# A change to a kernel

A Trainium2 kernel in Tile. Each change is traced through the code before it is run; then its result is given, and at the end why.

## The inputs

From the reference program:

~~~python
D_MODEL = 1024
BATCH = 1
SEQ = 2048
DEPTH = 1
CTX_LEN = 256
GRID_W = 64
D_MIX = D_MODEL
D_S5 = D_MIX // 2
D_HY = D_MIX - D_S5
S5_GROUP = 16
S5_GROUPS = D_S5 // S5_GROUP
S5_STATE = 64
S5_DT_MIN = 1e-3
S5_DT_MAX = 1e-1
HY_ORDER = 2
HY_BANDS = 16
HY_EMB = 1 + 2 * HY_BANDS
HY_FILTER_HIDDEN = 64
HY_DECAY_TARGET = 1e-2
HY_FAST_DECAY = 0.3
HY_SLOW_DECAY = 1.5
SHORT_CONV = 3
D_FF = 4 * D_MODEL
N_MOD = 6
POS_BASE = 10000.0
EPS = 1e-6
kernel_name = "hymba_s5_hyena_prefix_dit_block"
_first_inputs = setup_inputs
_narrow_inputs = setup_inputs
~~~

The reference program's inputs, by name, type and shape:

~~~text
x: float32 [1, 2048, 1024]
c: float32 [1, 1024]
ctx: float32 [1, 256, 1024]
c_ctx: float32 [1024]
ada_w: float32 [1, 1024, 6144]
ada_b: float32 [1, 6144]
norm1_g: float32 [1, 1024]
w_in: float32 [1, 1024, 2048]
s5_a_re: float32 [1, 2, 32, 64]
s5_a_im: float32 [1, 2, 32, 64]
s5_log_step: float32 [1, 2, 32]
s5_b_re: float32 [1, 2, 32, 64, 16]
s5_b_im: float32 [1, 2, 32, 64, 16]
s5_c_re: float32 [1, 2, 32, 16, 64]
s5_c_im: float32 [1, 2, 32, 16, 64]
s5_d: float32 [1, 512]
s5_glu_w: float32 [1, 512, 1024]
s5_glu_b: float32 [1, 1024]
hy_conv_w: float32 [1, 3, 1536]
hy_conv_b: float32 [1, 1536]
hy_f_w1: float32 [1, 33, 64]
hy_f_b1: float32 [1, 64]
hy_f_w2: float32 [1, 64, 64]
hy_f_b2: float32 [1, 64]
hy_f_freq: float32 [1, 64]
hy_f_w3: float32 [1, 64, 2048]
hy_decay: float32 [1, 2, 512]
hy_bias: float32 [1, 2, 512]
mix_g_s5: float32 [1, 512]
mix_g_hy: float32 [1, 512]
w_out: float32 [1, 1024, 1024]
norm2_g: float32 [1, 1024]
mlp_w1: float32 [1, 1024, 4096]
mlp_w2: float32 [1, 4096, 1024]
final_g: float32 [1024]
~~~

## The kernel

This version passes the check below. Parts that the changes do not touch are left out, as marked.

~~~python
import math
from contextlib import ExitStack
import numpy as np
import concourse.bass as bass
import concourse.tile as tile
from concourse import mybir
F32 = mybir.dt.float32
F32R = mybir.dt.float32r
I32 = mybir.dt.int32
AF = mybir.ActivationFunctionType
ALU = mybir.AluOpType
ADD, SUB, MUL, MAX, MIN = ALU.add, ALU.subtract, ALU.mult, ALU.max, ALU.min
SEQ, D, CTX, DFF = 2048, 1024, 256, 4096
NT = 16
HP = 0
ZP = -2000
ZSH = 0.8
HSH = 1.0
S5S = 0.85
WM = 1
FP = 0
FSH = 1.0
NS = 50
XB = 2
VB = 2
ASH = 0.9
OWP = 0
S5P = 0
AP = -2000
POOL_GP = 2
SWS = 0.8
SWP = 0
CWB = 2
MAGIC = 12582912.0
# ... lines 35 to 39 left out
PI_CLAMP = 3.1415925
TWO_PI = 2 * PI_CLAMP
def _tables():
# ... lines 43 to 47 left out
    def enc(p):
        ang = (p[:, None].astype(f) * omega[None, :]).astype(np.float64)
        return np.concatenate([np.sin(ang), np.cos(ang)], axis=-1).astype(f)
    c["posrow"] = np.tile(enc(np.arange(32)), (4, 1))
# ... lines 52 to 67 left out
    N = 4096
    k1 = np.arange(32)
    def st1(n1v, kk):
        th = 2 * np.pi * ((n1v * kk) % 64) / 64
        return np.cos(th), -np.sin(th)
    def rows(n1v):
        o = np.zeros((2, 32))
        for kk in k1:
            re, im = st1(n1v, kk)
            o[0, kk] = re
            o[1, kk] = im if kk else st1(n1v, 32)[0]
        return o
# ... lines 80 to 85 left out
    d1 = np.zeros((2, 2, 2, 32, 2, 2, 32))
# ... lines 87 to 136 left out
    return c
def dap(t, off, dims):
    return bass.AP(tensor=t.tensor, offset=t.offset + off, ap=dims)
class Build:
    def __init__(self, nc, tc, es, I, out, dbg=None, stop=None):
        self.nc, self.tc, self.es, self.I, self.out = nc, tc, es, I, out
        self.dbg = dbg or {}
        self.stop = stop
        self.const = es.enter_context(tc.tile_pool(name="const", bufs=1))
        self.dram = es.enter_context(tc.tile_pool(name="dram", bufs=1, space=bass.MemoryType.DRAM))
    def banks(self, name, **tags):
        assert sum(tags.values()) <= 8
        pool = self.tc.tile_pool(name=name, bufs=1, space=bass.MemoryType.PSUM, reuse_waits="tile")
        self.tags = tags
        return pool
    def ps(self, tag, cols=512):
        return self.psum.tile([128, 512], F32, tag=tag, name=tag, bufs=self.tags[tag])[:, 0:cols]
    def load(self, out, in_):
        self.nc.sync.dma_start(out=out, in_=in_)
    def split(self, h, l, src, leng=None):
        nc = self.nc
        nc.scalar.copy(out=h, in_=src)
        (leng or nc.gpsimd).tensor_tensor(out=l, in0=src, in1=h.bitcast(F32), op=SUB)
    def mm3(self, out, ah, al, bh, bl, start, stop):
        mm = self.nc.tensor.matmul
        mm(out=out, lhsT=ah, rhs=bh, start=start, stop=False)
        mm(out=out, lhsT=ah, rhs=bl, start=False, stop=False)
        mm(out=out, lhsT=al, rhs=bh, start=False, stop=stop)
    def token_rows(self, t, jj):
        return dap(t, jj * D, [[16 * D, 4], [64 * D, 32], [1, D]])
    def columns(self, pool, rows):
        nc, n = self.nc, sum(c for _, c in rows)
        R = pool.tile([n, 128], F32, name="R")
        r = 0
        for nm, c in rows:
            self.load(R[r:r + c, :], dap(self.I[nm], 0, [[128, c], [1, 128]]))
            r += c
        return R
    def turned(self, R, n):
        nc = self.nc
        p = self.ps("tr")
        nc.tensor.transpose(p[:, 0:n], R, self.ident[0:n, 0:n])
        col = self.const.tile([128, n], F32, name="col")
        nc.vector.tensor_copy(out=col, in_=p[:, 0:n])
        return col
    def setup(self):
        nc, I, const = self.nc, self.I, self.const
        R = self.columns(const, [("c", 8), ("c_ctx", 8)])
        self.ident = const.tile([128, 128], F32, name="ident")
        self.load(self.ident, I["ident"])
        th = const.tile([16, 128], F32, name="th")
        nc.scalar.activation(out=th, in_=R, func=AF.Tanh, scale=0.5)
        nc.vector.scalar_tensor_tensor(out=th, in0=th, scalar=1.0, in1=R, op0=ADD, op1=MUL)
        nc.vector.tensor_scalar(out=th, in0=th, scalar1=0.5, scalar2=None, op0=MUL)
        p = self.ps("tr")
        nc.tensor.transpose(p[:, 0:16], th, self.ident[0:16, 0:16])
        self.cc = const.tile([128, 8, 2], F32, name="cc")
        nc.vector.tensor_copy(out=self.cc.rearrange("p k v -> p v k"),
                              in_=p[:, 0:16].rearrange("p (v k) -> p v k", v=2))
    def setup_rest(self):
        nc, I, const = self.nc, self.I, self.const
        self.ones = const.tile([128, 128], F32, name="ones")
        nc.vector.memset(self.ones, 1.0)
        self.mhalf = const.tile([128, 1], F32, name="mhalf")
        nc.vector.memset(self.mhalf, -0.5)
        R = self.columns(const, [("norm1_g", 8), ("norm2_g", 8), ("mix_g_s5", 4), ("mix_g_hy", 4), ("s5_glu_b", 8),
                                 ("ada_b", 48)])
        self.col = self.turned(R, 80)
    def setup_last(self):
        I, const = self.I, self.const
        self.posrow = const.tile([128, 512], F32, name="posrow")
        self.load(self.posrow, I["posrow"])
        self.s1 = const.tile([128, 2, 128], F32, name="s1")
        self.load(self.s1, I["s1"])
        self.fin = const.tile([128, 2, 128], F32, name="fin")
        self.load(self.fin, I["fin"])
    def ada_first(self, pool):
        nc, I = self.nc, self.I
        mod = self.const.tile([128, 2, 16], F32, name="mod1")
        self.gs1 = self.const.tile([128, 2, 8], F32, name="gs1")
        for hf in range(2):
            hs = slice(8 * hf, 8 * hf + 8)
            pp = [self.ps("u") for _ in range(2)]
            for k in range(8):
                t = pool.tile([128, 1024], F32, tag="ada", name="ada", bufs=3)
                self.load(t, I["ada_w"][0, k * 128:(k + 1) * 128, 1024 * hf:1024 * hf + 1024])
                for n in range(2):
                    nc.tensor.matmul(out=pp[n][0:2], lhsT=self.cc[:, k, :], rhs=t[:, n * 512:n * 512 + 512],
                                     start=(k == 0), stop=(k == 7))
            row = pool.tile([2, 1024], F32, tag="row", name="row", bufs=1)
            for n in range(2):
                nc.scalar.copy(out=row[:, n * 512:n * 512 + 512], in_=pp[n][0:2])
            p = self.ps("tr")
            for m in range(8):
                nc.tensor.transpose(p[:, 2 * m:2 * m + 2], row[:, m * 128:m * 128 + 128], self.ident[0:2, 0:2])
            for v in range(2):
                nc.vector.tensor_tensor(out=mod[:, v, hs], in0=p[:, v:16:2], in1=self.col[:, 32 + 8 * hf:40 + 8 * hf],
                                        op=ADD)
                if hf:
                    nc.vector.scalar_tensor_tensor(out=self.gs1[:, v], in0=mod[:, v, hs], scalar=1.0,
                                                   in1=self.col[:, 0:8], op0=ADD, op1=MUL)
        self.shift1 = mod[:, :, 0:8]
    def ada_rest(self, pool):
        nc, I = self.nc, self.I
        self.SGATE = self.dram.tile([2, 1024], F32, name="SGATE")
        mod = self.const.tile([128, 16], F32, name="mod2")
        for blk in range(4):
            acc = pool.tile([128, 1024], F32, tag="aacc", name="aacc", bufs=1)
            for k in range(8):
                t = pool.tile([128, 1024], F32, tag="ada", name="ada", bufs=2)
                self.load(t, I["ada_w"][0, k * 128:(k + 1) * 128, 1024 * (blk + 2):1024 * (blk + 3)])
                if k == 0:
                    nc.vector.tensor_scalar(out=acc, in0=t, scalar1=self.cc[:, k, 0:1], scalar2=None, op0=MUL)
                else:
                    nc.vector.scalar_tensor_tensor(out=acc, in0=t, scalar=self.cc[:, k, 0:1], in1=acc,
                                                   op0=MUL, op1=ADD)
                yield
            if blk in (0, 3):
                row = pool.tile([1, 1024], F32, tag="ada", name="grow", bufs=2)
                self.load(row, dap(I["ada_b"], 1024 * (blk + 2), [[1024, 1], [1, 1024]]))
                for n in range(2):
                    ns = slice(n * 512, n * 512 + 512)
                    p = self.ps("s5")
                    nc.tensor.matmul(out=p[0:1], lhsT=self.ones[:, 0:1], rhs=acc[:, ns], start=True, stop=True)
                    nc.vector.tensor_tensor(out=row[:, ns], in0=p[0:1], in1=row[:, ns], op=ADD)
                self.load(self.SGATE[blk // 3:blk // 3 + 1], row)
            else:
                o = 8 * (blk - 1)
                p = self.ps("s5")
                for m in range(8):
                    nc.tensor.matmul(out=p[:, m:m + 1], lhsT=acc[:, m * 128:128 + m * 128],
                                     rhs=self.ones[:, 0:1], start=True, stop=True)
                nc.vector.tensor_tensor(out=mod[:, o:o + 8], in0=p[:, 0:8], in1=self.col[:, 56 + o:64 + o], op=ADD)
        self.shift2 = mod[:, 0:8]
        self.gs2 = self.const.tile([128, 8], F32, name="gs2")
        nc.vector.scalar_tensor_tensor(out=self.gs2, in0=mod[:, 8:16], scalar=1.0, in1=self.col[:, 8:16],
                                       op0=ADD, op1=MUL)
    def gates(self):
        self.gate1, self.gate2 = [self.late.tile([128, 1024], F32, name=f"gate{i}") for i in range(2)]
        for i, g in enumerate((self.gate1, self.gate2)):
            self.load(g, dap(self.SGATE, 1024 * i, [[0, 128], [1, 1024]]))
    def sin_reduced(self, pool, out_list, psum, bt, ft):
        nc = self.nc
        x = pool.tile([128, 512], F32, tag="f", name="sx", bufs=3)
        k = pool.tile([128, 512], F32, tag="fk", name="sk", bufs=1)
        nc.scalar.activation(out=x, in_=psum, func=AF.Identity, scale=ft, bias=bt)
        nc.vector.tensor_scalar(out=k, in0=x, scalar1=MAGIC, scalar2=None, op0=ADD)
        nc.vector.scalar_tensor_tensor(out=x, in0=k, scalar=MAGIC, in1=x, op0=SUB, op1=SUB)
        for dst, sl, view in out_list:
            nc.scalar.activation(out=dst, in_=view(x[sl]), func=AF.Sin, scale=-TWO_PI)
    def filters(self, pool):
        nc, I = self.nc, self.I
        w1 = pool.tile([66, 128], F32, name="w1")
        w2 = pool.tile([128, 128], F32, name="w2")
# ... lines 291 to 294 left out
        R = pool.tile([3, 2, 64], F32, name="v3")
# ... lines 296 to 298 left out
        for blk in range(4):
            emb = pool.tile([66, 512], F32, tag=("fe", "win")[blk // 3], name="emb", bufs=3 - blk // 3)
# ... lines 301 to 305 left out
        vt = pool.tile([128, 3], F32, name="vt")
        nc.vector.tensor_scalar(out=vt[:, 0:1], in0=v3[:, 0:1], scalar1=1.0 / (2 * math.pi), scalar2=None, op0=MUL)
        nc.vector.tensor_scalar(out=vt[:, 1:3], in0=v3[:, 1:3], scalar1=vt[:, 0:1], scalar2=None, op0=MUL)
        hb = pool.tile([128, 32, 128], F32, name="hb")
        nc.gpsimd.memset(hb[0:64, :, 64:128], 0.0)
        nc.gpsimd.memset(hb[64:128, :, 0:64], 0.0)
        for blk in range(4):
            if blk:
                self.load(embs[blk], I["emb"][:, blk * 512:blk * 512 + 512])
            p = self.ps("sn")
            nc.tensor.matmul(out=p, lhsT=w1, rhs=embs[blk], start=True, stop=True)
            h1 = pool.tile([128, 512], F32, tag="win", name="h1", bufs=2)
            self.sin_reduced(pool, [(h1, slice(0, 128), lambda a: a)], p, vt[:, 1:2], vt[:, 0:1])
            p = self.ps("sn")
            nc.tensor.matmul(out=p, lhsT=w2, rhs=h1, start=True, stop=True)
            vw = lambda a: a.rearrange("p (q m) -> p q m", m=64)
            self.sin_reduced(pool, [(hb[0:64, blk * 8:blk * 8 + 8, 0:64], slice(0, 64), vw),
                                    (hb[64:128, blk * 8:blk * 8 + 8, 64:128], slice(64, 128), vw)],
                             p, vt[:, 2:3], vt[:, 0:1])
            if blk == 0:
                nc.vector.memset(hb[64:128, 0, 64:65], 0.0)
        w3 = pool.tile([128, 2, 512], F32, name="w3")
        for d in range(2):
            self.load(w3[64 * d:64 * d + 64], dap(I["hy_f_w3"], d * 512, [[2048, 64], [1024, 2], [1, 512]]))
        dec = pool.tile([128, 2, 512], F32, name="dec")
        self.load(dec, dap(I["hy_decay"], 0, [[0, 128], [512, 2], [1, 512]]))
        nc.vector.scalar_tensor_tensor(out=dec.rearrange("p a b -> p (a b)"), in0=dec.rearrange("p a b -> p (a b)"),
                                       scalar=-1.0, in1=dec.rearrange("p a b -> p (a b)"), op0=MUL, op1=MAX)
        tneg = pool.tile([128, 32], F32, name="tneg")
        self.load(tneg, I["tneg"])
        d1 = pool.tile([128, 2, 128], F32, name="d1")
        self.load(d1, I["d1"])
        yield
        self.SF = []
        for o in range(2):
            SF = self.dram.tile([4, 32, 32, 512], F32, name=f"SF{o}")
            self.SF.append(SF)
            SFw = SF.rearrange("a k q c -> (a k) q c")
            for q in range(32):
                p = self.ps(("f1", "sn")[q % 2])
                nc.tensor.matmul(out=p, lhsT=hb[:, q, :], rhs=w3[:, o, :], start=True, stop=True)
                win = pool.tile([128, 512], F32, tag="win", name="win", bufs=2)
                nc.scalar.activation(out=win, in_=dec[:, o, :], func=AF.Exp, scale=tneg[:, q:q + 1])
                f = pool.tile([128, 512], F32, tag="f", name="f", bufs=3)
                nc.vector.tensor_tensor(out=f, in0=p, in1=win, op=MUL)
                if q == 0:
                    brow = pool.tile([1, 512], F32, tag="fk", name="brow", bufs=1)
                    self.load(brow, dap(I["hy_bias"], 512 * o, [[512, 1], [1, 512]]))
                    nc.vector.tensor_tensor(out=f[0:1, :], in0=f[0:1, :], in1=brow, op=ADD)
                p2 = self.ps(("f2", "u")[q % 2 if 32 * o + q < NS else 0])
                nc.tensor.matmul(out=p2, lhsT=d1[:, 0 if q == 0 else 1, :], rhs=f, start=True, stop=True)
                e = pool.tile([128, 512], F32, tag="fe", name="fe", bufs=3)
                nc.scalar.copy(out=e, in_=p2)
                self.load(SFw[:, q, :], e)
                yield
    def rstd(self, pool, ssq, n):
        nc = self.nc
        r = pool.tile([128, 1], F32, tag="rstd", name="rstd")
        nc.vector.tensor_scalar(out=r, in0=ssq, scalar1=1.0 / n, scalar2=1e-6, op0=MUL, op1=ADD)
        nc.gpsimd.tensor_tensor(out=r, in0=r, in1=self.mhalf, op=ALU.pow)
        return r
    def h_tile(self, pool, jj):
        nc = self.nc
        xt = pool.tile([128, 1024], F32, tag="xt", name="xt", bufs=self.xbufs)
        self.load(xt, self.token_rows(self.I["x"], jj))
        pc = pool.tile([128, 512], F32, tag="pc", name="pc")
        self.load(pc, dap(self.I["poscol"], jj * 512, [[16 * 512, 4], [0, 32], [1, 512]]))
        nc.gpsimd.tensor_tensor(out=xt[:, 0:512], in0=xt[:, 0:512], in1=self.posrow, op=ADD)
        nc.gpsimd.tensor_tensor(out=xt[:, 512:1024], in0=xt[:, 512:1024], in1=pc, op=ADD)
        return xt
    def normT(self, pool, xt, gs, sh, xs=None):
        nc = self.nc
        v = pool.tile([128, 8, 128], F32, tag="v", name="v", bufs=self.vbufs)
        ss = pool.tile([128, 1], F32, tag="ssq", name="ssq")
# ... lines 380 to 393 left out
    def proj_buffers(self):
        dram = self.dram
        self.SHN = dram.tile([NT, 128, 8, 128], F32, name="SHN")
        self.SG = [dram.tile([NT, 128, 512], F32, name=f"SG{o}") for o in range(2)]
        self.SA = [dram.tile([4, 32, 32, 512], F32, name=f"SA{o}") for o in range(2)]
        self.SU = dram.tile([512, 8, 288], F32, name="SU")
        self.SHALO = dram.tile([6, 128, 512], F32, name="SHALO")
        self.zrow = self.I["zrow"]
    def wblock(self, pool, blk, rpool):
        nc = self.nc
        hs, ls = [], []
        for k in range(8):
            raw = rpool.tile([128, 512], F32, tag="raw", name="raw", bufs=2)
            self.load(raw, self.I["w_in"][0, k * 128:k * 128 + 128, blk * 512:blk * 512 + 512])
            h = pool.tile([128, 512], F32R, tag="wh", name="wh", bufs=8)
            l = pool.tile([128, 512], F32R, tag="wl", name="wl", bufs=8)
            self.split(h, l, raw, leng=(nc.gpsimd, nc.vector)[k % 2])
            hs.append(h)
            ls.append(l)
        return hs, ls
    def cwblock(self, pool, blk):
        cw = pool.tile([128, 4, 512], F32, tag="cw", name="cw", bufs=CWB)
        self.load(cw[:, 0:3, :], dap(self.I["hy_conv_w"], blk * 512, [[0, 128], [1536, 3], [1, 512]]))
        self.load(cw[:, 3, :], dap(self.I["hy_conv_b"], blk * 512, [[0, 128], [1, 512]]))
        return cw
    def newHT(self, pool, n, bufs=2):
        return [pool.tile([128, 8, n], F32R, tag="hth", name="hth", bufs=bufs),
                pool.tile([128, 8, n], F32R, tag="htl", name="htl", bufs=bufs)]
    def splitHT(self, HT, c, v):
        sl = slice(c * 128, c * 128 + 128)
        for e, ks in ((self.nc.vector, slice(0, 4)), (self.nc.gpsimd, slice(4, 8))):
            self.split(HT[0][:, ks, sl], HT[1][:, ks, sl], v[:, ks], leng=e)
    def u_pass(self, pool, WU):
        nc, I = self.nc, self.I
        def proj(W, HT, m):
            p = self.ps("u", 256)
            sl = slice(m * 128, m * 128 + 128)
            for k in range(8):
                self.mm3(p, W[0][k][:, sl], W[1][k][:, sl], HT[0][:, k, :], HT[1][:, k, :], k == 0, k == 7)
            return p
        def umm(HT, dst):
            for m in range(4):
                p = proj(WU, HT, m)
                e = pool.tile([128, 256], F32, tag="ue", name="ue")
                nc.scalar.copy(out=e, in_=p)
                dst(m, e)
        def prep1(g):
            HT = self.newHT(pool, 256)
            for c in range(2):
                jj = 2 * g + c
                xt = self.h_tile(pool, jj)
                v = self.normT(pool, xt, self.gs1[:, 0], self.shift1[:, 0])
                self.load(self.SHN[jj], v)
                self.splitHT(HT, c, v)
            return HT
        def prepc():
            HT = self.newHT(pool, 256)
            for s in range(2):
                xt = pool.tile([128, 1024], F32, tag="xt", name="xt", bufs=self.xbufs)
                self.load(xt, dap(I["ctx"], s * 4 * D, [[D, 4], [8 * D, 32], [1, D]]))
                v = self.normT(pool, xt, self.gs1[:, 1], self.shift1[:, 1])
                self.splitHT(HT, s, v)
            return HT
        nxt = prep1(0)
        for g in range(8):
            HT = nxt
            nxt = prep1(g + 1) if g < 7 else prepc()
            h, j = divmod(2 * g, 8)
            def store(m, e):
                self.load(self.SU[m * 128:m * 128 + 128, j:j + 2, 32 + 128 * h:160 + 128 * h],
                          e.rearrange("p (j t) -> p j t", j=2))
# ... lines 465 to 467 left out
    def z_pass(self, pool, blks):
# ... lines 469 to 471 left out
        def finish(blk, jj, m2):
            s = st[blk].pop(("s", jj))
            o = pool.tile([128, 512], F32, tag="zo", name="zo", bufs=1)
            nc.vector.tensor_tensor(out=o, in0=s, in1=m2, op=ADD)
            if blk == 0:
                self.stage1(pool, o, jj, self.SA[0], ("pk", "pu"))
            else:
                self.load(self.SG[blk - 1][jj], o)
        def zconv(blk, jj, p):
            d = st[blk]
            m = []
            for i in range(3):
                late = i == 2 and jj == NT - 1
                t = pool.tile([128, 512], F32, tag="m2l" if late else f"m{i}", name=f"m{i}",
# ... lines 486 to 490 left out
            s = pool.tile([128, 512], F32, tag="s15" if last else "s", name="s", bufs=1 if last else 2)
# ... lines 492 to 508 left out
        def halo(blk, i, m):
            self.load(self.SHALO[2 * blk + i], m)
            sh = pool.tile([128, 512], F32, tag=f"sh{i}", name="sh", bufs=1)
            if i == 0:
                self.load(sh[32:128], self.SHALO[2 * blk, 0:96])
                self.load(sh[1:32], self.SHALO[2 * blk, 96:127])
                self.load(sh[0:1], self.zrow)
            else:
                self.load(sh[0:96], self.SHALO[2 * blk + 1, 32:128])
                self.load(sh[96:127], self.SHALO[2 * blk + 1, 1:32])
                self.load(sh[127:128], self.zrow)
            return sh
        def prep(jj):
            HT = self.newHT(pool, 128)
            v = pool.tile([128, 8, 128], F32, tag="v", name="v", bufs=1)
            self.load(v, self.SHN[jj])
            self.splitHT(HT, 0, v)
            return HT
        steps = [(blk, jj) for blk, _ in blks for jj in [NT - 1] + list(range(NT - 1))]
        makers = dict(blks)
        HT = prep(NT - 1)
        for i, (blk, jj) in enumerate(steps):
            if blk not in cw:
                cw[blk] = self.cwblock(pool, blk)
                W = makers[blk]()
# ... lines 534 to 539 left out
    def stage1(self, pool, u, jj, SA, tags):
        nc = self.nc
        SAw = SA.rearrange("a k q c -> (a k) q c")
        for b in range(2):
            p = self.ps(tags[b])
            nc.tensor.matmul(out=p, lhsT=self.s1[:, b, :], rhs=u, start=True, stop=True)
            e = pool.tile([128, 512], F32, tag="be", name="s1e", bufs=3)
            nc.scalar.copy(out=e, in_=p)
            self.load(SAw[:, 16 * b + jj, :], e)
    def conv_spectral(self, pool, o):
        nc, I = self.nc, self.I
        SB = self.dram.tile([4, 32, 32, 512], F32, name=f"SB{o}")
        SBw = SB.rearrange("a q k c -> (a q) k c")
        for k1 in range(32):
            fg = pool.tile([128, 256], F32, tag="fg", name="fg", bufs=3)
            self.load(fg, I["fg"][k1])
            a = pool.tile([128, 512], F32, tag="af", name="af", bufs=3)
            self.load(a, self.SF[o][:, k1])
            u = pool.tile([128, 512], F32, tag="au", name="au", bufs=3)
# ... lines 559 to 564 left out
            ka = pool.tile([128, 512], F32, tag="ka", name="ka")
            kb = pool.tile([128, 512], F32, tag="kb", name="kb")
# ... lines 567 to 574 left out
            m1 = pool.tile([128, 512], F32, tag="m1", name="m1")
            m2 = pool.tile([128, 512], F32, tag="m2", name="m2")
# ... lines 577 to 582 left out
            e = pool.tile([128, 512], F32, tag="be", name="be", bufs=3)
# ... lines 584 to 587 left out
    def conv_final(self, pool, o, jj):
        nc = self.nc
        p = self.ps(("pk", "z" if self.wide else "pk")[jj % 2])
        for b in range(2):
            t = pool.tile([128, 512], F32, tag="af", name="bq", bufs=3)
            self.load(t, self.SB[:, 16 * b + jj])
            nc.tensor.matmul(out=p, lhsT=self.fin[:, b, :], rhs=t, start=(b == 0), stop=(b == 1))
        g = pool.tile([128, 512], F32, tag="au", name="gx", bufs=3)
        self.load(g, self.SG[o][jj])
        z = pool.tile([128, 512], F32, tag="m1", name="zz")
        nc.vector.tensor_tensor(out=z, in0=p, in1=g, op=MUL)
        return z
    def exp_parts(self, pool, x, tag):
        nc = self.nc
        shp = [x.shape[0], x.shape[1]]
        k = pool.tile(shp, F32, name=tag + "k")
        q = pool.tile(shp, F32, name=tag + "q")
        ki = pool.tile(shp, I32, name=tag + "i")
# ... lines 606 to 615 left out
    def s5_params(self, pool, tmp):
        nc, I = self.nc, self.I
        TT, STT, TS = nc.vector.tensor_tensor, nc.vector.scalar_tensor_tensor, nc.vector.tensor_scalar
        T64 = lambda nm: tmp.tile([64, 64], F32, name=nm)
        ar, ai, ls = T64("ar"), T64("ai"), tmp.tile([64, 1], F32, name="ls")
# ... lines 621 to 624 left out
        step = tmp.tile([64, 1], F32, name="step")
# ... lines 626 to 630 left out
        E, EM = T64("E"), T64("EM")
# ... lines 632 to 640 left out
        sn, sh, cm = T64("sn"), T64("shalf"), T64("cm")
# ... lines 642 to 644 left out
        PR = tmp.tile([64, 20, 64], F32, tag="PR", name="PR", bufs=1)
        PI = tmp.tile([64, 20, 64], F32, tag="PI", name="PI", bufs=1)
# ... lines 647 to 666 left out
        tb = tmp.tile([64, 4, 64], F32, name="tb")
        def cmul(o, a, b, n):
            u = tb[:, 0:n, :]
            br = PR[:, b:b + 1, :].to_broadcast([64, n, 64])
            bi = PI[:, b:b + 1, :].to_broadcast([64, n, 64])
            xr, xi, yr, yi = PR[:, a:a + n], PI[:, a:a + n], PR[:, o:o + n], PI[:, o:o + n]
            TT(out=yr, in0=xr, in1=br, op=MUL)
            TT(out=u, in0=xi, in1=bi, op=MUL)
            TT(out=yr, in0=yr, in1=u, op=SUB)
            TT(out=yi, in0=xr, in1=bi, op=MUL)
            TT(out=u, in0=xi, in1=br, op=MUL)
            TT(out=yi, in0=yi, in1=u, op=ADD)
# ... lines 679 to 686 left out
        def trans(P2, idxs):
            p = self.ps("s5")
            for i, ix in enumerate(idxs):
                nc.tensor.transpose(p[:, i * 64:i * 64 + 64], P2[:, ix].rearrange("a b c -> a (b c)"),
                                    self.ident[0:64, 0:64])
            return p
        self.pw = {n: pool.tile([128, 9, 64], F32, name="pw" + n) for n in ("s1", "s2", "c1", "c2")}
# ... lines 694 to 697 left out
        self.lamr = self.const.tile([128, 12, 32], F32, name="lamr")
        self.lami = self.const.tile([128, 12, 2, 32], F32, name="lami")
        fD = [tmp.tile([128, 64], F32, name=f"fD{v}") for v in range(2)]
        for v in range(2):
            P2 = tmp.tile([64, 20, 2, 64], F32, tag="big", name="P2", bufs=1)
# ... lines 703 to 722 left out
        for v, nm in enumerate(("s5_b_re", "s5_b_im")):
            raw = tmp.tile([64, 64, 16], F32, tag="craw", name="braw", bufs=1)
            self.load(raw, dap(I[nm], 0, [[1024, 64], [16, 64], [1, 16]]))
            dup = tmp.tile([64, 16, 2, 64], F32, tag="big", name="bdup", bufs=1)
            for d in range(2):
                nc.gpsimd.tensor_copy(out=dup[:, :, d, :], in_=raw.rearrange("g p c -> g c p"))
            b = tmp.tile([128, 64, 16], F32, tag="P" + "RI"[v], name="bD", bufs=1)
# ... lines 730 to 737 left out
        self.bb = [pool.tile([128, 64, 16], F32, name=f"bb{v}") for v in range(2)]
        t2 = tmp.tile([128, 64, 16], F32, tag="craw", name="t2", bufs=1)
# ... lines 740 to 747 left out
        for v, nm in enumerate(("s5_c_re", "s5_c_im")):
            raw = tmp.tile([128, 8, 2, 64], F32, tag="craw", name="craw", bufs=1)
            for d in range(2):
                self.load(raw[:, :, d, :], dap(I[nm], 0, [[64, 128], [8192, 8], [1, 64]]))
            cD = pool.tile([128, 64, 16], F32, name=f"cD{v}")
# ... lines 753 to 759 left out
        self.SY = self.dram.tile([32, 8, 16, 256], F32, name="SY")
        self.SPW = self.dram.tile([4, 128, 9 * 64], F32, name="SPW")
        self.SBC = self.dram.tile([4, 128, 64 * 16], F32, name="SBC")
# ... lines 763 to 766 left out
    def s5_weights(self, pool):
        nc = self.nc
        TT = nc.vector.tensor_tensor
        self.pw = {n: pool.tile([128, 9, 64], F32, name="pw" + n, bufs=1) for n in ("s1", "s2", "c1", "c2")}
        for i, n in enumerate(("s1", "s2", "c1", "c2")):
            self.load(self.pw[n].rearrange("p a b -> p (a b)"), self.SPW[i])
        bc = [pool.tile([128, 64, 16], F32, name=f"bc{i}", bufs=1) for i in range(4)]
# ... lines 774 to 776 left out
        dcol = pool.tile([16, 32], F32, name="dcol", bufs=1)
        self.load(dcol, dap(self.I["s5_d"], 0, [[1, 16], [16, 32]]))
        dg = pool.tile([16, 32, 16], F32, name="dg", bufs=1)
        TT(out=dg, in0=self.ident[0:16, 0:16].unsqueeze(1).to_broadcast([16, 32, 16]),
           in1=dcol.unsqueeze(2).to_broadcast([16, 32, 16]), op=MUL)
        self.SWI = self.dram.tile([128, 2, 32, 128], F32, name="SWI")
        self.SCL = self.dram.tile([128, 2, 32, 144], F32, name="SCL")
        self.STZ = self.dram.tile([128, 32, 128], F32, name="STZ")
        for q in range(8):
            gq = slice(4 * q, 4 * q + 4)
            wts, cls = [], []
            for d in range(2):
                gs = slice(32 * d + 4 * q, 32 * d + 4 * q + 4)
                def pw(n, hi, rev):
                    a = self.pw[n][:, 0:hi, gs]
                    a = a[:, ::-1, :] if rev else a
                    return a.rearrange("p t g -> p g t").unsqueeze(3).to_broadcast([128, 4, hi, 16])
                def cv(a, n):
                    return a[:, gs, :].unsqueeze(2).to_broadcast([128, 4, n, 16])
                t = pool.tile([128, 4, 9, 16], F32, tag="clt", name="clt", bufs=1)
                cl = pool.tile([128, 4, 9, 16], F32, tag="cl", name="cl", bufs=3)
# ... lines 798 to 801 left out
                wt = pool.tile([128, 4, 8, 16], F32, tag="wt", name="wt", bufs=3)
                t = pool.tile([128, 4, 8, 16], F32, tag="wtt", name="wtt", bufs=1)
# ... lines 804 to 810 left out
                wi = pool.tile([128, 512], F32, tag="wi", name="wi")
# ... lines 812 to 815 left out
            KM = pool.tile([16, 4, 15, 16], F32, tag="KM", name="KM", bufs=1)
# ... lines 817 to 830 left out
    def s5_in(self, pool, part, NG):
        nc = self.nc
        g0, NP = NG * part, NG // 2
        WI = pool.tile([128, 2, NG, 128], F32, tag="WI", name="WI", bufs=1)
        U = pool.tile([128, NG, 288], F32, tag="U", name="U")
# ... lines 836 to 839 left out
        X = [pool.tile([128, 2, NP, 288], F32, tag=f"X{d}", name=f"X{d}", bufs=2) for d in range(2)]
# ... lines 841 to 851 left out
    def s5_scan(self, pool, part, NG, d, eng, g0, n_g, X, SR):
        nc, TT = self.nc, eng.tensor_tensor
        NP = NG // 2
# ... lines 855 to 858 left out
        tt = [pool.tile([128, 2, n_g, 32], F32, tag=f"tt{tg}{i}", name="tt", bufs=1) for i in range(2)]
        def cmac(o, ix, n, x, add):
            t = [a[:, :, :, 0:n] for a in tt]
            L0 = self.lamr[:, ix, lc].unsqueeze(1).unsqueeze(3).to_broadcast([128, 2, n_g, n])
            L1 = self.lami[:, ix, :, lc].unsqueeze(3).to_broadcast([128, 2, n_g, n])
            TT(out=t[0], in0=L0, in1=x, op=MUL)
            TT(out=t[1], in0=L1, in1=x[:, ::-1], op=MUL)
            TT(out=t[0], in0=t[0], in1=t[1], op=ADD)
            TT(out=o, in0=add, in1=t[0], op=ADD)
        def xs(a, n=32):
            return X[:, :, gs, a:a + n]
        def slot(m):
            return xs(32 + (m % 2) * 128 + (m // 2) * 32)
# ... lines 872 to 879 left out
        E = pool.tile([128, 2, n_g, 32], F32, tag=f"E{tg}", name="E", bufs=1)
# ... lines 881 to 899 left out
    def s5_part(self, pool, part, after, NG):
        nc = self.nc
        g0, NP = NG * part, NG // 2
        U, X = self.s5_live.pop(part)
        CL = pool.tile([128, 2, NG, 144], F32, tag="CL", name="CL", bufs=1)
        TZ = pool.tile([128, NG, 128], F32, tag="TZ", name="TZ", bufs=1)
# ... lines 906 to 908 left out
        S = [pool.tile([128, NP, 2, 256], F32, tag="WS", name="SR", bufs=2) for d in range(2)]
# ... lines 910 to 918 left out
        for gq in range(NG // 4):
            Y = pool.tile([128, 4, 256], F32, tag="Y", name="Y", bufs=1)
# ... lines 921 to 931 left out
    def s5(self, pool, NG=4):
        self.s5_live = {}
        parts = 32 // NG
        yield from self.s5_in(pool, 0, NG)
        for q in range(parts):
            self.pool_gp = POOL_GP * NG // 8
            yield from self.s5_part(pool, q, self.s5_in(pool, q + 1, NG) if q < parts - 1 else iter(()), NG)
    def glu(self, pool):
        nc, I = self.nc, self.I
        self.SM = self.dram.tile([4, 128, 8, 2, 128], F32, name="SM")
        wh = pool.tile([128, 4, 1024], F32R, name="gwh", bufs=1)
        wl = pool.tile([128, 4, 1024], F32R, name="gwl", bufs=1)
        for k in range(4):
            raw = pool.tile([128, 1024], F32, tag="graw", name="graw")
            self.load(raw, I["s5_glu_w"][0, k * 128:k * 128 + 128, :])
            self.split(wh[:, k], wl[:, k], raw)
        self.rs5 = self.const.tile([128, NT], F32, name="rs5")
        def norm(blk, total):
            pr = self.ps("sy")
            for b in range(2):
                nc.tensor.matmul(out=pr[:, b:b + 1], lhsT=total[:, b * 128:b * 128 + 128],
                                 rhs=self.ones[:, 0:1], start=True, stop=True)
            r = pool.tile([128, 2], F32, tag="grs", name="grs")
            nc.vector.tensor_scalar(out=r, in0=pr[:, 0:2], scalar1=1.0 / 512, scalar2=1e-6, op0=MUL, op1=ADD)
            nc.gpsimd.tensor_tensor(out=self.rs5[:, 2 * blk:2 * blk + 2], in0=r,
                                    in1=self.mhalf.to_broadcast([128, 2]), op=ALU.pow)
        for blk in range(8):
            y = pool.tile([128, 4, 256], F32, tag="gy", name="gy")
            for k in range(4):
                self.load(y[:, k], self.SY[8 * k:8 * k + 8, blk])
            yh = pool.tile([128, 4, 256], F32R, tag="gyh", name="gyh")
            yl = pool.tile([128, 4, 256], F32R, tag="gyl", name="gyl")
            for k in range(4):
                self.split(yh[:, k], yl[:, k], y[:, k])
            for m in range(4):
# ... lines 967 to 973 left out
                sg = pool.tile([128, 256], F32, tag="gsg", name="gsg")
                nc.scalar.activation(out=sg, in_=pp[0], func=AF.Sigmoid, bias=self.col[:, 28 + m:29 + m])
                s = pool.tile([128, 256], F32, tag="gs", name="gs")
# ... lines 977 to 979 left out
                sq = pool.tile([128, 256], F32, tag="gsq" if m else "gsum", name="gsq")
# ... lines 981 to 990 left out
    def out_weights(self, pool, rpool, W):
        nc = self.nc
        W[0] = pool.tile([128, 8, 1024], F32R, name="owh")
        W[1] = pool.tile([128, 8, 1024], F32R, name="owl")
        for k in range(8):
            raw = rpool.tile([128, 1024], F32, tag="graw", name="oraw")
            self.load(raw, self.I["w_out"][0, k * 128:k * 128 + 128, :])
            nc.vector.scalar_tensor_tensor(out=raw, in0=raw, scalar=self.col[:, 16 + k:17 + k], in1=self.gate1,
                                           op0=MUL, op1=MUL)
            self.split(W[0][:, k], W[1][:, k], raw)
            yield
    def out_tile(self, pool, W, jj, y, SH1, HN):
# ... lines 1003 to 1005 left out
        s = pool.tile([128, 4, 128], F32, tag="os", name="os", bufs=1)
        self.load(s, self.SM[:, :, i, h, :].rearrange("m c p -> c m p"))
        sh = pool.tile([128, 4, 128], F32R, tag="osh", name="osh")
        sl = pool.tile([128, 4, 128], F32R, tag="osl", name="osl")
        self.split(sh, sl, s)
        yh = pool.tile([128, 4, 128], F32R, tag="oyh", name="oyh")
        yl = pool.tile([128, 4, 128], F32R, tag="oyl", name="oyl")
        ss = pool.tile([128, 1], F32, tag="oss", name="oss")
        nc.scalar.activation(out=pool.tile([128, 512], F32, tag="oyq", name="oyq", bufs=1), in_=y, func=AF.Square, accum_out=ss)
# ... lines 1015 to 1019 left out
        xt = self.h_tile(pool, jj)
# ... lines 1021 to 1032 left out
        v = self.normT(pool, xt, self.gs2, self.shift2, pool.tile([128, 1024], F32, tag="hs", name="hs", bufs=1))
        HN(jj, v)
    def mlp_half(self, pool, rpool, hn, acc, jjs, fill):
        nc, I = self.nc, self.I
        FC = 256
        def w1_load(fc):
            wh = pool.tile([128, 8, FC], F32R, tag="w1h", name="w1h", bufs=1)
            wl = pool.tile([128, 8, FC], F32R, tag="w1l", name="w1l", bufs=1)
            for q in range(2):
                raw = rpool.tile([128, 4, FC], F32, tag="wraw", name="w1r", bufs=2)
                self.load(raw, dap(I["mlp_w1"], q * 512 * DFF + fc * FC, [[DFF, 128], [128 * DFF, 4], [1, FC]]))
                self.split(wh[:, 4 * q:4 * q + 4], wl[:, 4 * q:4 * q + 4], raw)
            return wh, wl
        def w2_load(fc):
            wh = pool.tile([128, 2, 1024], F32R, tag="w2h", name="w2h", bufs=1)
            wl = pool.tile([128, 2, 1024], F32R, tag="w2l", name="w2l", bufs=1)
            for m in range(2):
                raw = rpool.tile([128, 1024], F32, tag="wraw", name="w2r", bufs=2)
                self.load(raw, I["mlp_w2"][0, fc * FC + m * 128:fc * FC + m * 128 + 128, :])
                nc.vector.tensor_tensor(out=raw, in0=raw, in1=self.gate2, op=MUL)
                self.split(wh[:, m], wl[:, m], raw)
            return wh, wl
        def up(fc):
            wh, wl = w1_load(fc)
            hid = {}
            for tb in range(2):
                for m in range(2):
# ... lines 1060 to 1063 left out
                    r = pool.tile([128, 512], F32, tag="hr", name="hr")
                    nc.scalar.activation(out=r, in_=p, func=AF.Relu)
                    nc.vector.tensor_tensor(out=r, in0=p, in1=r, op=MUL)
                    h = pool.tile([128, 512], F32R, tag="hh", name="hh", bufs=6)
                    l = pool.tile([128, 512], F32R, tag="hl", name="hl", bufs=6)
# ... lines 1069 to 1071 left out
        def down(fc, hid):
            wh, wl = w2_load(fc)
            for t in range(8):
                tb, c = divmod(t, 4)
                cs = slice(c * 128, c * 128 + 128)
                for n in range(2):
                    ns = slice(n * 512, n * 512 + 512)
                    p = self.ps("dn")
                    for m in range(2):
                        h, l = hid[tb, m]
                        self.mm3(p, h[:, cs], l[:, cs], wh[:, m, ns], wl[:, m, ns], m == 0, m == 1)
                    nc.vector.tensor_tensor(out=acc[t][:, ns], in0=p, in1=acc[t][:, ns], op=ADD)
        nf = DFF // FC
        prev = up(0)
# ... lines 1086 to 1091 left out
        for t in range(8):
            o = pool.tile([128, 1024], F32, tag="of", name="of")
            ss = pool.tile([128, 1], F32, tag="fss", name="fss")
            nc.scalar.activation(out=o, in_=acc[t], func=AF.Square, accum_out=ss)
            r = self.rstd(pool, ss, D)
            nc.vector.scalar_tensor_tensor(out=o, in0=acc[t], scalar=r, in1=self.fing, op0=MUL, op1=MUL)
            self.load(self.token_rows(self.out, jjs[t]), o)
    def weave(self, *streams):
        streams = [st + (False, 0, 1.0)[len(st) - 2:] for st in streams]
        order = sorted(((i + 0.5) / st[1] * st[4], j) for j, st in enumerate(streams) for i in range(st[1]))
        tc = self.tc
        base = count = tc.cur_priority
        for _, j in order:
            start = tc.cur_priority = (count if WM else base) - streams[j][3]
            next(streams[j][0], None)
            count += tc.cur_priority - start
        tc.cur_priority = count if WM else base
        for st in streams:
            if st[2]:
                for _ in st[0]:
                    pass
    def run(self):
        nc, tc, I = self.nc, self.tc, self.I
        P = lambda nm, bufs=2, side="left": tc.tile_pool(name=nm, bufs=bufs, side=side, reuse_waits="tile")
        B = lambda nm, **t: self.banks(nm, **t)
# ... lines 1117 to 1120 left out
        with B("pE", tr=2, sn=1, f1=1, f2=1, u=2, s5=1) as self.psum:
            self.setup()
            with P("F", 1, side="right") as pf, P("AR", side="right") as par:
                fl = self.filters(pf)
                with P("A1") as pa, P("St", 1) as tmp, P("S", 1) as ps:
                    next(fl)
                    self.setup_rest()
                    self.ada_first(pa)
                    self.setup_last()
                    self.s5_params(ps, tmp)
                self.weave((fl, NS, 0), (self.ada_rest(par), 32, 1, AP, ASH))
                self.xbufs, self.vbufs = XB, VB
                with P("U") as pu:
                    WU = self.wblock(pw, 0, pw2)
                    self.weave((self.u_pass(pu, WU), 8, 1), (fl, 64 - NS, 1, FP, FSH))
        WV = self.wblock(pw2, 1, pw2)
        with ExitStack() as es:
# ... lines 1138 to 1148 left out
            self.SZ = self.dram.tile([NT, 128, 512], F32, name="SZ")
            def hyena():
                yield from self.conv_spectral(self.hy, 0)
                for jj in range(NT):
                    z = self.conv_final(self.hy, 0, jj)
                    self.stage1(self.hy, z, jj, self.SA[1], ("pu", "pu"))
                    yield
                self.wide = True
                yield from self.conv_spectral(self.hy, 1)
                for jj in range(NT):
                    z = self.conv_final(self.hy, 1, jj)
                    self.load(self.SZ[jj], z)
                    yield
# ... lines 1162 to 1171 left out
            with P("G") as pg:
                self.gates()
                W = {}
                self.weave((hg, 16, 1, HP), (self.glu(pg), 8, 1), (self.out_weights(ow, pg, W), 8, 1, OWP))
        self.fing = self.late.tile([128, 1024], F32, name="fing")
        self.load(self.fing, dap(I["final_g"], 0, [[0, 128], [1, 1024]]))
        with P("N", 1) as pn:
            SH1 = self.dram.tile([NT, 128, 1024], F32, name="SH1")
            SHN2 = self.dram.tile([2, 128, 4, 8, 128], F32, name="SHN2")
            def new_hn():
                return [[pn.tile([128, 8, 512], F32R, tag=f"hn{tb}{v}", name="hn") for v in range(2)]
                        for tb in range(2)]
            hn = new_hn()
            def HN(jj, v):
                tb, c = divmod(jj % 8, 4)
                cs = slice(c * 128, c * 128 + 128)
                if jj < 8:
                    self.split(hn[tb][0][:, :, cs], hn[tb][1][:, :, cs], v)
                else:
                    self.load(SHN2[tb, :, c], v)
            with B("pO", tr=2, pt=2, oa=2, ob=2) as self.psum, P("O") as po:
# ... lines 1193 to 1195 left out
                for jj in range(NT):
                    y = po.tile([128, 512], F32, tag="oy", name="oy")
# ... lines 1198 to 1200 left out
            with B("pM", up=4, dn=4) as self.psum, P("M") as pm:
                for hf in range(2):
                    acc = [pm.tile([128, 1024], F32, tag=f"acc{t}", name="acc", bufs=1) for t in range(8)]
                    if hf == 0:
                        for tag, n in (("hr", 2), ("hh", 6), ("hl", 6)):
                            pm.tile([128, 512], F32 if tag == "hr" else F32R, tag=tag, name=tag, bufs=n)
                    else:
                        hn = new_hn()
                        for tb in range(2):
                            for c in range(4):
                                v = pm.tile([128, 8, 128], F32, tag="vr", name="vr", bufs=1)
# ... lines 1212 to 1214 left out
                    def fill():
                        for t in range(8):
                            self.load(acc[t], SH1[8 * hf + t])
                    self.mlp_half(pm, mp, hn, acc, list(range(8 * hf, 8 * hf + 8)), fill)
_INS = ['x', 'c', 'ctx', 'c_ctx', 'ada_w', 'ada_b', 'norm1_g', 'w_in',
# ... lines 1220 to 1224 left out
def kernel(**inputs):
# ... lines 1226 to 1230 left out
    for name, a in given:
        arrays[f"in_{name}"] = a
        args[name] = nc.dram_tensor(f"in_{name}", a.shape, mybir.dt.from_np(a.dtype), kind="ExternalInput").ap()
    out = nc.dram_tensor("out_0", (1, SEQ, D), F32, kind="ExternalOutput").ap()
    with tile.TileContext(nc, schedule_with_timeline_sim=True) as tc, ExitStack() as es:
        Build(nc, tc, es, args, out).run()
    r = run_bass_kernel_spmd(nc, [arrays], core_ids=[0])
    return r.results[0]["out_0"]
~~~

## The check

Each version is built for the chip and then run in the instruction-level simulator with its race detector on. The run must end, and the outputs must be finite and agree with the reference within bounds. A version can fail by a data race, a semaphore race, a deadlock, NaN or inf, wrong values, a read of memory that it has not written, or a refusal by the build. The simulator fills memory that was never written with NaN and refuses most reads of bytes that still belong to an earlier tile. Tile gives a tile its slot at its first write; tiles of one tag take their slots in the order in which the code first writes them, while other ready work may be reordered; a deadlock over slots is found when the kernel is built.

## Change 1, to the kernel above

~~~diff
--- before.py
+++ after.py
@@ -21,6 +21,9 @@
 FP = 0
 FSH = 1.0
 NS = 50
+ADB = 3
+F2 = 0
+FLB = 2
 XB = 2
 VB = 2
 ASH = 0.9
@@ -218,12 +221,12 @@
             hs = slice(8 * hf, 8 * hf + 8)
             pp = [self.ps("u") for _ in range(2)]
             for k in range(8):
-                t = pool.tile([128, 1024], F32, tag="ada", name="ada", bufs=3)
+                t = pool.tile([128, 1024], F32, tag="ada", name="ada", bufs=ADB)
                 self.load(t, I["ada_w"][0, k * 128:(k + 1) * 128, 1024 * hf:1024 * hf + 1024])
                 for n in range(2):
                     nc.tensor.matmul(out=pp[n][0:2], lhsT=self.cc[:, k, :], rhs=t[:, n * 512:n * 512 + 512],
                                      start=(k == 0), stop=(k == 7))
-            row = pool.tile([2, 1024], F32, tag="row", name="row", bufs=1)
+            row = pool.tile([2, 1024], F32, tag="aacc", name="row", bufs=1)
             for n in range(2):
                 nc.scalar.copy(out=row[:, n * 512:n * 512 + 512], in_=pp[n][0:2])
             p = self.ps("tr")
@@ -243,7 +246,7 @@
         for blk in range(4):
             acc = pool.tile([128, 1024], F32, tag="aacc", name="aacc", bufs=1)
             for k in range(8):
-                t = pool.tile([128, 1024], F32, tag="ada", name="ada", bufs=2)
+                t = pool.tile([128, 1024], F32, tag="ada", name="ada", bufs=ADB)
                 self.load(t, I["ada_w"][0, k * 128:(k + 1) * 128, 1024 * (blk + 2):1024 * (blk + 3)])
                 if k == 0:
                     nc.vector.tensor_scalar(out=acc, in0=t, scalar1=self.cc[:, k, 0:1], scalar2=None, op0=MUL)
@@ -252,7 +255,7 @@
                                                    op0=MUL, op1=ADD)
                 yield
             if blk in (0, 3):
-                row = pool.tile([1, 1024], F32, tag="ada", name="grow", bufs=2)
+                row = pool.tile([1, 1024], F32, tag="ada", name="grow", bufs=ADB)
                 self.load(row, dap(I["ada_b"], 1024 * (blk + 2), [[1024, 1], [1, 1024]]))
                 for n in range(2):
                     ns = slice(n * 512, n * 512 + 512)
@@ -324,26 +327,32 @@
                              p, vt[:, 2:3], vt[:, 0:1])
             if blk == 0:
                 nc.vector.memset(hb[64:128, 0, 64:65], 0.0)
-        w3 = pool.tile([128, 2, 512], F32, name="w3")
-        for d in range(2):
-            self.load(w3[64 * d:64 * d + 64], dap(I["hy_f_w3"], d * 512, [[2048, 64], [1024, 2], [1, 512]]))
         dec = pool.tile([128, 2, 512], F32, name="dec")
         self.load(dec, dap(I["hy_decay"], 0, [[0, 128], [512, 2], [1, 512]]))
         nc.vector.scalar_tensor_tensor(out=dec.rearrange("p a b -> p (a b)"), in0=dec.rearrange("p a b -> p (a b)"),
                                        scalar=-1.0, in1=dec.rearrange("p a b -> p (a b)"), op0=MUL, op1=MAX)
         tneg = pool.tile([128, 32], F32, name="tneg")
         self.load(tneg, I["tneg"])
-        d1 = pool.tile([128, 2, 128], F32, name="d1")
+        d1 = pool.tile([128, 2, 128], F32, tag="fk", name="d1")
         self.load(d1, I["d1"])
+        w3h, w3l = [pool.tile([128, 2, 512], F32R, name=f"w3{i}") for i in range(2)]
+        for o in range(2):
+            w3 = pool.tile([128, 512], F32, tag="f", name="w3", bufs=3)
+            for d in range(2):
+                self.load(w3[64 * d:64 * d + 64], dap(I["hy_f_w3"], 1024 * o + 512 * d, [[2048, 64], [1, 512]]))
+            self.split(w3h[:, o], w3l[:, o], w3)
+        d1h, d1l = [pool.tile([128, 2, 128], F32R, name=f"d1{i}") for i in range(2)]
+        self.split(d1h, d1l, d1)
         yield
-        self.SF = []
-        for o in range(2):
-            SF = self.dram.tile([4, 32, 32, 512], F32, name=f"SF{o}")
-            self.SF.append(SF)
-            SFw = SF.rearrange("a k q c -> (a k) q c")
-            for q in range(32):
-                p = self.ps(("f1", "sn")[q % 2])
-                nc.tensor.matmul(out=p, lhsT=hb[:, q, :], rhs=w3[:, o, :], start=True, stop=True)
+        self.SF = [self.dram.tile([4, 32, 32, 512], F32, name=f"SF{o}") for o in range(2)]
+        SFw = [SF.rearrange("a k q c -> (a k) q c") for SF in self.SF]
+        for q in range(32):
+            hh = pool.tile([128, 128], F32R, tag="hbh", name="hbh", bufs=2)
+            hl = pool.tile([128, 128], F32R, tag="hbl", name="hbl", bufs=2)
+            self.split(hh, hl, hb[:, q, :])
+            for o in range(2):
+                p = self.ps(("f1", "sn")[o])
+                self.mm3(p, hh, hl, w3h[:, o, :], w3l[:, o, :], True, True)
                 win = pool.tile([128, 512], F32, tag="win", name="win", bufs=2)
                 nc.scalar.activation(out=win, in_=dec[:, o, :], func=AF.Exp, scale=tneg[:, q:q + 1])
                 f = pool.tile([128, 512], F32, tag="f", name="f", bufs=3)
@@ -352,11 +361,18 @@
                     brow = pool.tile([1, 512], F32, tag="fk", name="brow", bufs=1)
                     self.load(brow, dap(I["hy_bias"], 512 * o, [[512, 1], [1, 512]]))
                     nc.vector.tensor_tensor(out=f[0:1, :], in0=f[0:1, :], in1=brow, op=ADD)
-                p2 = self.ps(("f2", "u")[q % 2 if 32 * o + q < NS else 0])
-                nc.tensor.matmul(out=p2, lhsT=d1[:, 0 if q == 0 else 1, :], rhs=f, start=True, stop=True)
+                p2 = self.ps(("f2", "u")[o if 2 * q + o < NS else 0])
+                v = 0 if q == 0 else 1
+                if F2:
+                    fh = pool.tile([128, 512], F32R, tag="fh", name="fh", bufs=2)
+                    fl = pool.tile([128, 512], F32R, tag="fl", name="fl", bufs=FLB)
+                    self.split(fh, fl, f)
+                    self.mm3(p2, d1h[:, v], d1l[:, v], fh, fl, True, True)
+                else:
+                    nc.tensor.matmul(out=p2, lhsT=d1[:, v, :], rhs=f, start=True, stop=True)
                 e = pool.tile([128, 512], F32, tag="fe", name="fe", bufs=3)
                 nc.scalar.copy(out=e, in_=p2)
-                self.load(SFw[:, q, :], e)
+                self.load(SFw[o][:, q, :], e)
                 yield
     def rstd(self, pool, ssq, n):
         nc = self.nc
@@ -1090,9 +1106,9 @@
             prev = cur
         down(nf - 1, prev)
         for t in range(8):
-            o = pool.tile([128, 1024], F32, tag="of", name="of")
+            o = pool.tile([128, 1024], F32, tag="of", name="of", bufs=3)
             ss = pool.tile([128, 1], F32, tag="fss", name="fss")
-            nc.scalar.activation(out=o, in_=acc[t], func=AF.Square, accum_out=ss)
+            nc.scalar.activation(out=pool.tile([128, 1024], F32, tag="fsq", name="fsq", bufs=1), in_=acc[t], func=AF.Square, accum_out=ss)
             r = self.rstd(pool, ss, D)
             nc.vector.scalar_tensor_tensor(out=o, in0=acc[t], scalar=r, in1=self.fing, op0=MUL, op1=MUL)
             self.load(self.token_rows(self.out, jjs[t]), o)
@@ -1122,10 +1138,10 @@
             self.setup()
             with P("F", 1, side="right") as pf, P("AR", side="right") as par:
                 fl = self.filters(pf)
-                with P("A1") as pa, P("St", 1) as tmp, P("S", 1) as ps:
+                with P("St", 1) as tmp, P("S", 1) as ps:
                     next(fl)
                     self.setup_rest()
-                    self.ada_first(pa)
+                    self.ada_first(par)
                     self.setup_last()
                     self.s5_params(ps, tmp)
                 self.weave((fl, NS, 0), (self.ada_rest(par), 32, 1, AP, ASH))
@@ -1236,3 +1252,4 @@
         Build(nc, tc, es, args, out).run()
     r = run_bass_kernel_spmd(nc, [arrays], core_ids=[0])
     return r.results[0]["out_0"]
+TLS=True
~~~

### Trace

1. The hunks in order.
 - Constants: `ADB = 3`, `F2 = 0`, `FLB = 2`.
 - `ada_first`: tag `ada` takes `bufs=ADB`, still 3. `row` [2,1024] moves from tag `row` to tag `aacc`.
 - `ada_rest`: tag `ada` goes from 2 to 3 slots, for `t` and `grow`.
 - `filters`, before the yield: the resident `w3` [128,2,512] goes. `d1` moves to tag `fk`. New are `w3h`, `w3l`, `d1h`, `d1l` in F32R, and a staging `w3` [128,512] under tag `f`.
 - `filters`, the loop: q becomes the outer loop and o the inner one. `hbh`/`hbl` pairs are added, and `mm3` replaces the first matmul. PSUM tags become `("f1","sn")[o]` and `("f2","u")[o if 2*q+o < NS else 0]`. A branch on `F2` is added.
 - `mlp_half`: `of` gets 3 slots, and a new tag `fsq` has 1.
 - `run`: pool `A1` goes and `ada_first` uses `par`. `TLS=True` is appended at module level.

2. Tag `ada` and tag `aacc` in pool AR. `ada_first` writes 16 `ada` tiles, two sets of eight over 3 slots, each read by two matmuls. `ada_rest` follows with 32 more tiles and two `grow` rows under the same tag and the same count 3. The `aacc` order is row(hf 0), row(hf 1), acc(blk 0) to acc(blk 3).
 Is any of these held by something that waits on a later one? `row` is read only by the eight transposes of its own half. `acc` is read only by its own block's matmuls, before the next `acc` is written. Each accessor ends before its successor is needed, which closes this.
 `row` called without a `bufs` difference: both sites say `bufs=1`. The sizes are equal in the free dimension at 4 KiB.

3. Source of `w3`. The old read was `dap(I["hy_f_w3"], d * 512, [[2048, 64], [1024, 2], [1, 512]])`. The new one has offset `1024 * o + 512 * d` and dims `[[2048, 64], [1, 512]]`. For o=1, d=1 the offset is 1536, the same element as before at index 1 of the middle dimension. The two loads fill partitions 0 to 63 and 64 to 127, so all 128 rows are written before `self.split` reads them. Values agree.

4. Split operands. `split` does `nc.scalar.copy(out=h, in_=src)` and a GpSimd subtraction of SBUF tiles. Here `src` is `hb[:, q, :]`, `w3` or `d1`, all in SBUF, so GpSimd touches no PSUM, which the Trainium skill forbids it. `hb` is complete: the two memsets cover the off-diagonal blocks, and four `blk` trips each write eight q values of the diagonal blocks, 32 in all.

5. First matmul. `mm3(p, hh, hl, w3h[:, o, :], w3l[:, o, :], True, True)` issues start on the first of three matmuls and stop on the last, with 512 fp32 columns in one bank. On the PSUM page of the Trainium skill the first matmul of a group clears the bits and the next two add. The group is the bank's only open one, since `f1` and `sn` each have one slot. Closed.

6. PSUM choice and the generator count. The count of yields is 1 before the loop and 32*2=64 inside it. The first weave takes `NS`=50. Those are 2q+o = 0 to 49, exactly the trips where `u` may be used. The last such trip is q=24, o=1 with `u`; q=25, o=1 uses `f2`, when `u_pass` owns `u`. The change of index expression matches the change of loop order. Closed.

7. Local name `fl` inside `filters` is assigned only under `if F2:` and shadows nothing there; `fl` in `run` is a separate local. `SFw[o][:, q, :]` indexes the new list properly. Both `SF` tensors are written in full, 32 rows each.

8. Tag `fk` in pool F. The pool is opened as `P("F", 1, side="right")`, so its default is one slot. Users of the tag, in the order of the code:
 - `k = pool.tile([128, 512], F32, tag="fk", name="sk", bufs=1)`, eight times in `sin_reduced`;
 - `d1 = pool.tile([128, 2, 128], F32, tag="fk", name="d1")`, written by `self.load(d1, I["d1"])`;
 - `brow = pool.tile([1, 512], F32, tag="fk", name="brow", bufs=1)`, at q=0, o=0 and again at q=0, o=1.
 The eighth `sk` is last read by the subtraction that makes `x`, so `d1` gets the slot. Question: when does `d1` give it up? A tile's release depends on all of its accessors.

9. Accessors of `d1`. The `self.split(d1h, d1l, d1)` reads it twice. If that were all, it would be free before the loop. With `F2 = 0`, however, the taken branch is the `else`: `nc.tensor.matmul(out=p2, lhsT=d1[:, v, :], rhs=f, start=True, stop=True)`. That reads `d1` at q=0 (v=0) for o=0 and o=1, at q=1 (v=1), at q=16, and on to q=31, o=1: 64 reads. The slot of `fk` is therefore held until the 64th.

10. The first trip by hand. At q=0, o=0, `f` is made from `p` and `win`. Then `self.load(brow, ...)` is the first write of `brow` and needs the only slot of `fk`, held by `d1`. Next comes `nc.vector.tensor_tensor(out=f[0:1, :], in0=f[0:1, :], in1=brow, op=ADD)`, which needs `brow`. Then the matmul with `lhsT=d1[:, v, :], rhs=f` needs that updated `f`.
 So `brow` waits for the release of `d1`, that release waits for this matmul, and the matmul waits for the addition, which waits for `brow`. The cycle is closed. Could a reordering avoid it? Writing `brow` before `d1` is excluded, because tiles of one tag are first written in code order. The matmul cannot move above the addition either, as it reads row 0 of `f`. Could a second slot exist? Neither the pool default nor `bufs=1` gives one.

11. Remaining places.
 - `fsq` receives the discarded squares, while `ss` still takes the accumulator output. `o` is now written first by `scalar_tensor_tensor` from `acc[t]`, `r` and `fing`, in full, before its store. `fsq` with one slot only chains its activations, eight in each half. That closes.
 - Space: pool F loses 5 KiB per partition and gains 8 + 2 + 2 = 12 KiB. AR grows 4 KiB while `A1` with 16 KiB leaves the first phase. In the `U` phase the growth is about 11 KiB, in `M` 8 KiB. The full totals cannot be formed, since parts of `run`, `normT` and `u_pass` are left out.
 - `d1h` and `d1l` are written and read by no matmul, which is harmless.

12. Weighing. The cycle of step 10 rests wholly on printed lines, needs no particular schedule and arises at the first trip of the filter loop. A lack of space remains a lesser possibility that the printed lines do not settle. The rest of the change holds together. The forecast is that the build finds a deadlock over the single slot of tag `fk`, with `brow` waiting for `d1`.

Verdict before the run: it deadlocks (chance of passing: 3 in 100).

### Result

The version deadlocked.

~~~text
DeadlockException: Deadlock detected!
Tile brow_706 (needed by I-707, InstDMACopy from kernel.py::158) is waiting for a slot of tag 'fk' of pool 'F' (bufs=1); all of that tag's slots are held by d1_209.
Tile sn_792 (needed by I-793, InstMatmult from kernel.py::165) is waiting for a slot of tag 'sn' (without tag= or offset=, a tile's tag is its name) of pool 'pE' (bufs=1); all of that tag's slots are held by sn_756.
Tile f_762 (needed by I-763, InstTensorTensor from kernel.py::359) is waiting for a slot of tag 'f' (without tag= or offset=, a tile's tag is its name) of pool 'F' (bufs=3); all of that tag's slots are held by f_704, f_726, f_749.
Tile win_796 (needed by I-797, InstActivation from kernel.py::357) is waiting for a slot of tag 'win' (without tag= or offset=, a tile's tag is its name) of pool 'F' (bufs=2); all of that tag's slots are held by win_760, win_780.
Tile hbh_841 (needed by I-843, InstTensorCopy from kernel.py::161) is waiting for a slot of tag 'hbh' (without tag= or offset=, a tile's tag is its name) of pool 'F' (bufs=2); all of that tag's slots are held by hbh_772, hbh_808.
Tile f1_812 (needed by I-813, InstMatmult from kernel.py::165) is waiting for a slot of tag 'f1' (without tag= or offset=, a tile's tag is its name) of pool 'pE' (bufs=1); all of that tag's slots are held by f1_776.
Tile hth_1950 (needed by I-1984, InstTensorCopy from kernel.py::161) is waiting for a slot of tag 'hth' (without tag= or offset=, a tile's tag is its name) of pool 'U' (bufs=2); all of that tag's slots are held by hth_1660, hth_1734.
Tile xt_2367 (needed by I-2368, InstDMACopy from kernel.py::158) is waiting for a slot of tag 'xt' (without tag= or offset=, a tile's tag is its name) of pool 'U' (bufs=2); all of that tag's slots are held by xt_2151, xt_2187.
[cut]
~~~

## Trying a fix

Steps 8 to 10 of the trace found this fault. `brow_706` waits for tag `fk` of pool F (bufs=1), held by `d1_209`, which the `else` matmul keeps reading. The cut message's other waits are consistent with following from it. Putting `brow` in tag `fe` breaks the cycle without adding space; each `brow` there ends at its addition.

~~~diff
--- before.py
+++ after.py
@@ -359,5 +359,5 @@
                 nc.vector.tensor_tensor(out=f, in0=p, in1=win, op=MUL)
                 if q == 0:
-                    brow = pool.tile([1, 512], F32, tag="fk", name="brow", bufs=1)
+                    brow = pool.tile([1, 512], F32, tag="fe", name="brow", bufs=3)
                     self.load(brow, dap(I["hy_bias"], 512 * o, [[512, 1], [1, 512]]))
                     nc.vector.tensor_tensor(out=f[0:1, :], in0=f[0:1, :], in1=brow, op=ADD)
~~~

`d1` becomes the last printed user of `fk` and may keep its slot through all 64 reads. In `fe` the order is `brow`, `e`, `brow`, `e`; each `brow` ends at its addition and each `e` at its store, so three slots close no cycle. A `brow` row takes 2 KiB, as `e` does, so no tag grows. The main risk is space: about 11 KiB more in the `U` phase and 8 KiB in `M`. Chance of passing: 85 in 100.

The patched version passed the check.

The run confirms that `brow` in tag `fe` removes the deadlock and that the space the forecast feared for `U` and `M` suffices; the patched version was not run on a chip. The patch cures the fault, and `d1` stays in `fk` as the change intended. At q=0 `brow` takes a turn in the three slots of `fe`, where it can delay an `e`.

## Why change 1 failed

The rule is that a tile holds its slot until its last access, so a one-slot tag cannot pass to a next tile on which one of those accesses depends. It comes from Tile's releases, the code's `bufs` and the message.

Before the change `d1` had its own default tag, so the same matmul and `brow` did not compete for a slot.

On a chip. The build stops while the instructions are being ordered, so no program exists and nothing reaches a chip.

The trace in hindsight. The forecast was right. Steps 8 to 10 decided it, and the message confirms them.

The sums of step 11 for pool F hold: 5 KiB lost against 8 + 2 + 2 = 12 KiB gained. The 16 KiB for `A1` holds too: three `ada` slots of 4 KiB and one `row` of 4 KiB. The lack of space that step 12 left open did not arise, since the patched version passed with `ADB = 3` and with every tile of the change kept.

One sentence of step 2 is false: `acc` is not read only by its block's matmuls, since seven `scalar_tensor_tensor` per block also read it as `in1=acc`. Those reads come before the matmuls of the same block, so the conclusion of step 2 stands.

To carry over. When a long-lived tile is moved onto a one-slot tag, list its accesses on the branch that the flags really take, and check that none of them depends on the next tile of that tag.
